# A change to a kernel

A Trainium2 kernel in raw Bass. Each change is traced through the code before it is run; then its result is given, and at the end why.

## The inputs

From the reference program:

~~~python
D_MODEL = 1024
BATCH = 1
SEQ = 512
DEPTH = 2
MEM_LEN = 256
N_EVEN = (DEPTH + 1) // 2
N_ODD = DEPTH // 2
MIX_WIDTH = D_MODEL
EPS = 1e-6
Q_BLOCK = 128
HGRN_DIM = 128
HGRN_WIDTH = MIX_WIDTH // 2
HGRN_HEADS = HGRN_WIDTH // HGRN_DIM
HGRN_CHUNK = 64
DIFF_WIDTH = MIX_WIDTH - HGRN_WIDTH
DIFF_HEADS = 4
DIFF_V_DIM = DIFF_WIDTH // DIFF_HEADS
DIFF_QK_DIM = DIFF_V_DIM // 2
FOX_WIDTH = MIX_WIDTH // 2
FOX_HEADS = 8
FOX_DIM = FOX_WIDTH // FOX_HEADS
CONV_CH = MIX_WIDTH - FOX_WIDTH
CONV_WIDTH = 31
XATTN_HEADS = 4
XATTN_DIM = D_MODEL // XATTN_HEADS
D_FF = 2816
EVEN_IN = 4 * HGRN_WIDTH + 3 * DIFF_WIDTH
EVEN_SPLITS = [HGRN_WIDTH, 2 * HGRN_WIDTH, 3 * HGRN_WIDTH, 4 * HGRN_WIDTH,
               4 * HGRN_WIDTH + DIFF_WIDTH, 4 * HGRN_WIDTH + 2 * DIFF_WIDTH]
ODD_IN = 3 * FOX_WIDTH + FOX_HEADS + 2 * CONV_CH
ODD_SPLITS = [FOX_WIDTH, 2 * FOX_WIDTH, 3 * FOX_WIDTH, 3 * FOX_WIDTH + FOX_HEADS,
              3 * FOX_WIDTH + FOX_HEADS + CONV_CH]
~~~

The reference program's inputs, by name, type and shape:

~~~text
x: float32 [1, 512, 1024]
mem: float32 [1, 256, 1024]
ffn_norm_pre: float32 [2, 2, 1024]
ffn_norm_post: float32 [2, 2, 1024]
ffn_w_gate: float32 [2, 2, 1024, 2816]
ffn_w_up: float32 [2, 2, 1024, 2816]
ffn_w_down: float32 [2, 2, 2816, 1024]
mix_norm_pre: float32 [2, 1024]
mix_norm_post: float32 [2, 1024]
even_w_in: float32 [1, 1024, 3584]
even_w_out: float32 [1, 1024, 1024]
hgrn_lb_logits: float32 [1, 512]
hgrn_norm_g: float32 [1, 512]
diff_lambda: float32 [1, 4, 64]
diff_norm_g: float32 [1, 512]
odd_w_in: float32 [1, 1024, 2568]
odd_w_out: float32 [1, 1024, 1024]
fox_f_bias: float32 [1, 8]
conv_w: float32 [1, 31, 512]
conv_b: float32 [1, 512]
conv_ln_g: float32 [1, 512]
conv_ln_b: float32 [1, 512]
xattn_norm_pre: float32 [2, 1024]
xattn_norm_post: float32 [2, 1024]
mem_norm_g: float32 [2, 1024]
xattn_w_q: float32 [2, 1024, 1024]
xattn_w_kv: float32 [2, 1024, 2048]
xattn_w_o: float32 [2, 1024, 1024]
~~~

## The kernel

This version passes the check below. Parts that the changes do not touch are left out, as marked.

~~~python
import math
from collections import Counter
import numpy as np
import concourse.bass as bass
from concourse import mybir
D = 1024
SEQ = 512
MEM = 256
FF = 2816
DEPTH = 2
assert (DEPTH + 1) // 2 == 1
P = 128
KT = D // P
# ... lines 14 to 17 left out
GC = 512
PK = 2
RAW_SLOTS = 4
SPLIT_SLOTS = 4
# ... lines 22 to 34 left out
MEM_G, HGRN_G, DIFF_G, CONV_B, LN_G, LN_B, CONV_TAPS = 64, 80, 84, 88, 92, 96, 100
# ... lines 36 to 47 left out
def stages():
    out = []
    def ffn(l, j):
        for n, (_, ng) in enumerate(FF_GROUPS):
            out.append(("gate_up", l, (j, n), ng, KT // PK))
            if n < len(FF_GROUPS) - 1:
                out.append(("quads", l, (j, n), 1, len(quad_pieces())))
            else:
                out.append(("down", l, (j, n), 2, ng))
    for l in range(DEPTH):
        ffn(l, 0)
        out.append(("even_in", l, None, 7, 4) if l % 2 == 0 else ("odd_in", l, None, 6, 4))
        late = l % 2
        out.append(("kv", l, None, KV_GROUPS - late, 2))
        out.append(("mix_out", l, "late_kv" if late else None, 2, 4))
        out.append(("xq", l, None, 2, 4))
        out.append(("xo", l, None, 2, 4))
# ... lines 65 to 73 left out
def build(nc, A, out):
    f32, f32r, bf16, i8 = mybir.dt.float32, mybir.dt.float32r, mybir.dt.bfloat16, mybir.dt.int8
    ALU, ACT, AX = mybir.AluOpType, mybir.ActivationFunctionType, mybir.AxisListType
    MUL, ADD, SUB = ALU.mult, ALU.add, ALU.subtract
# ... lines 78 to 80 left out
    def place(name, shape, dt=f32, at=None, size=FLOAT):
        n = (int(np.prod(shape[1:])) * size + 31) // 32 * 32
        if at is None:
            at = top[0]
            top[0] += n
        assert at + n <= nc.sbuf_usable_end, (name, at + n - nc.sbuf_usable_end)
        return nc.alloc_sbuf_tensor_at(name, shape, dt, offset=at)
# ... lines 88 to 95 left out
    raw = place("raw", [P, RAW_SLOTS, PK, GC])
    whi = place("whi", [P, SPLIT_SLOTS, PK, GC], f32r)
    wlo = place("wlo", [P, SPLIT_SLOTS, PK, GC], f32r)
# ... lines 99 to 106 left out
    ones = place("ones", [P, P])
# ... lines 108 to 111 left out
    result_squares = place("result_squares", [P, TT, 2])
    h_squares = place("h_squares", [P, TT])
    var_in = place("var_in", [P, TT])
    rstd_in = place("rstd_in", [P, TT])
    rstd_in_hi = place("rstd_in_hi", [P, TT], f32r)
    rstd_in_lo = place("rstd_in_lo", [P, TT], f32r)
    ident_r = place("ident_r", [P, P], f32r)
# ... lines 119 to 124 stand in the diff
    head_sel = place("head_sel", [FOX_HEADS, FOX_HEADS, P], f32r)
    ident_bf = place("ident_bf", [P, P], bf16, size=2)
    causal_neg = place("causal_neg", [P, P], bf16, size=2)
    level_mask = place("level_mask", [P, len(LEVELS) + 1, P], i8, size=1)
    top[0] = (top[0] + 511) // 512 * 512
    w_at = top[0]
    at = lambda n: w_at + n * FLOAT
# ... lines 132 to 193 left out
    PS = nc.alloc_psum_tensor("ps", [P, 8, 512], f32)
    flat = lambda t: t.rearrange("p a b -> p (a b)")
    paired = lambda t: t.rearrange("p (a b) n -> p a (b n)", b=2)
    blocks_of = lambda b0, b1: PS[:, b0:b1, :].rearrange("p a (b j) -> p (a b) j", j=P)
    def sem(name):
        return nc.alloc_semaphore(name)
    x_loaded = [sem("first_half_loaded"), sem("second_half_loaded")]
    mem_loaded, rows_loaded, rest_loaded, small_loaded, stored = map(sem, (
# ... lines 202 to 207 stand in the diff
        "consts_ready", "tables_ready", "vec_ready", "rest_ready", "mem_squared", "mem_scaled", "memT_ready", "lam_exp"))
    transposed, x_transposed, post_gain_loaded, post_gain_used = map(sem, (
        "transposed", "x_transposed", "post_gain_loaded", "post_gain_used"))
    h_ready, xhi_ready, xlo_ready, m_hi_ready, m_lo_ready = map(sem, (
        "h_ready", "xhi_ready", "xlo_ready", "m_hi_ready", "m_lo_ready"))
    h_squared, ring_squared, ring_summed = map(sem, ("h_squared", "ring_squared", "ring_summed"))
    var_ready, rstd_ready, rstd_in_split, mean_ready, spread_ready, spread_used = map(sem, (
        "var_ready", "rstd_ready", "rstd_in_split", "mean_ready", "spread_ready", "spread_used"))
    gate_scaled, up_scaled, gate_silu, product_ready, sums_ready, mid_hi_ready, mid_lo_ready = map(sem, (
        "gate_scaled", "up_scaled", "gate_silu", "product_ready", "sums_ready", "mid_hi_ready", "mid_lo_ready"))
    w11_loaded, w12_loaded, w21_loaded, combined, product_done, product_read, product_copied = map(sem, (
        "w11_loaded", "w12_loaded", "w21_loaded", "combined", "product_done", "product_read", "product_copied"))
    tile_done, y_ready, y_squared, proj_ready, v_ready, y_mixed = map(sem, (
        "tile_done", "y_ready", "y_squared", "proj_ready", "v_ready", "y_mixed"))
    scores_ready, negmax_ready, exp_done, probs_ready = map(sem, (
        "scores_ready", "negmax_ready", "exp_done", "probs_ready"))
    probsT_ready, probsT_copied, o_ready, o_copied = map(sem, (
        "probsT_ready", "probsT_copied", "o_ready", "o_copied"))
    head_scaled, kv_copied, recip_ready = sem("head_scaled"), sem("kv_copied"), sem("recip_ready")
    half_read = sem("half_read")
    squares_added = sem("squares_added")
    pT_hi_ready, pT_lo_ready, xv_hi_ready, xv_lo_ready = map(sem, (
        "pT_hi_ready", "pT_lo_ready", "xv_hi_ready", "xv_lo_ready"))
    xk_hi_ready, xk_lo_ready, xq_hi_ready, xq_lo_ready = map(sem, (
        "xk_hi_ready", "xk_lo_ready", "xq_hi_ready", "xq_lo_ready"))
    softplus_ready, level_diff, level_exp, level_ready, level_scores, level_merged = map(sem, (
        "softplus_ready", "level_diff", "level_exp", "level_ready", "level_scores", "level_merged"))
    decay_ready, cross_ready, cross_scores, cross_copied, cum_ready, cum_hi_ready, cum_lo_ready = map(sem, (
        "decay_ready", "cross_ready", "cross_scores", "cross_copied", "cum_ready", "cum_hi_ready", "cum_lo_ready"))
    sigmoid_ready, conv_ready, conv_added, conv_summed, conv_centred, conv_scaled = map(sem, (
        "sigmoid_ready", "conv_ready", "conv_added", "conv_summed", "conv_centred", "conv_scaled"))
    y_silu, cv_scaled = sem("y_silu"), sem("cv_scaled")
    input_var_ready, input_rstd_ready, rows_scaled = map(sem, ("input_var_ready", "input_rstd_ready", "rows_scaled"))
    STAGES = stages()
# ... lines 242 to 253 left out
    def straight(kind, ng):
        return A_GROUPS if kind == "even_in" else ng
    def group_pieces(kind, g, n, arg=None):
        return 1 if kind == "odd_in" and ODD_COLS[g][0] == "c_f" else \
            n + 2 if arg == "late_kv" and g == 0 else n
    total_pieces = sum(group_pieces(kind, g, n, arg) for kind, _, arg, ng, n in STAGES for g in range(ng))
# ... lines 260 to 262 left out
        return kind in ("even_in", "odd_in", "xq") or (kind == "gate_up" and arg[1] == 0)
# ... lines 264 to 266 left out
    def ends_sublayer(kind, arg):
        return kind in ("mix_out", "xo", "down")
    def post_gain_rows(kind, l, arg):
        if kind == "down":
            return A["ffn_norm_post"][l, arg[0]:arg[0] + 1]
        return A["mix_norm_post" if kind == "mix_out" else "xattn_norm_post"][l:l + 1]
    def post_scale(kind):
        return 2.0 if kind == "down" else 1.0
    def scaled_rows(kind, l, arg):
        return kind == "gate_up" and (l, arg[0]) != (0, 0)
    def opens_scaled(n_stage):
        return n_stage + 1 < len(STAGES) and STAGES[n_stage + 1][0] == "gate_up"
    def opens(n_stage):
        return n_stage + 1 < len(STAGES)
# ... lines 281 to 284 left out
    raw_of, raw_split, passes = [], [], []
    for kind, _, arg, ng, n in STAGES:
        if kind != "quads":
            for _ in range(sum(group_pieces(kind, g, n, arg) for g in range(ng))):
                raw_of.append(len(raw_split))
                raw_split.append(len(raw_of) - 1)
            continue
        place_of = lambda name, q: len(raw_of) + piece_of(quad_units().index((name, q)))
        passes.append((len(raw_of), len(raw_split), FF_GROUPS[arg[1]][0]))
        raw_split += [place_of("B22", min(q + 1, QUADS - 1)) for q in range(0, QUADS, 2)]
        raw_of += [None] * n
    pass_of = {base: k for k, (base, _, _) in enumerate(passes)}
    units_at = {base + i: (k, units) for k, (base, _, _) in enumerate(passes) for i, units in enumerate(quad_pieces())}
# ... lines 298 to 302 left out
    def product_out(k, name):
        pairs = sum(opening(i) for i in range(k))
# ... lines 305 to 316 left out
    def sum_made(k, name, q):
        return len(SUMS) * k + 1 + SUMS.index(name if name == "T1" else name + (" late" if q == QUADS - 1 else " early"))
    def loaded_corners(k):
        return 16 * QUADS * (k + 1)
    def mid_number(l, j, g):
        return N_FF * (2 * l + j) + g
    def unit_source(k, name, q):
        first_raw = passes[k][1]
# ... lines 325 to 330 stand in the diff
            for i in range(group_pieces(kind, g, n, arg)):
                gated = kind == "gate_up" or from_h(kind, arg)
                first = gain_of(kind, l, arg) if gated else None
                wide = column_name(kind, g) == "c_f"
                piece_gain.append(None if not gated else [first + k for k in range(KT)] if wide else
                                  [first + PK * i + k for k in range(PK)])
    assert len(piece_gain) == total_pieces
    def piece_rows(t, slot, n):
        return t[:, slot].rearrange("p a (b n) -> p (a b) n", n=PK * GC // n)
    class Engine:
# ... lines 341 to 356 left out
        def group_done(self):
            self.eng.wait_ge(pieces_used, self.piece + SPLIT_SLOTS)
# ... lines 359 to 365 left out
    def _(sp):
# ... lines 367 to 381 left out
        def load(n, halves):
            slot = n % RAW_SLOTS
            if n >= RAW_SLOTS:
                sp.wait_ge(lo_made, raw_split[n - RAW_SLOTS] + 1 + RAW_SLOTS)
            for dst, src in halves(slot):
                sp.dma_start(dst, src).then_inc(raw_full[slot], 16)
        def load_corners(k, l, j, corners=range(3)):
            base, _, q0 = passes[k]
# ... lines 390 to 392 left out
            else:
                sp.wait_ge(lo_made, passes[k - 1][0] + len(quad_pieces()) + RAW_SLOTS)
                if q0 == 0:
                    sp.wait_ge(pieces_used, base - 4 * FF_GROUPS[0][1] + 1 + SPLIT_SLOTS)
# ... lines 397 to 401 left out
        def last_corner(w, k0, n):
            def halves(slot):
                for i in range(n):
                    yield raw[:, slot, i, :], w[k0 + 2 * i * P:k0 + (2 * i + 1) * P, GC:D]
            def columns_of(slot):
                for i in range(2):
                    c = slice(i * 256, (i + 1) * 256)
                    yield raw[:, slot, 0, c], w[k0:k0 + P, GC + i * 256:GC + (i + 1) * 256]
            return halves if n == 2 else columns_of
        def two_rows(w, k0, c0):
            def halves(slot):
                for i in range(2):
                    yield raw[:, slot, i, :], w[(k0 + i) * P:(k0 + i + 1) * P, c0:c0 + GC]
            return halves
        def gate_and_up(l, j, kp, c0):
            def halves(slot):
                for i, name in enumerate(("ffn_w_gate", "ffn_w_up")):
                    w = A[name][l, j].rearrange("(k p) n -> p k n", p=P)
                    yield raw[:, slot, :, i * 256:(i + 1) * 256], w[:, 2 * kp:2 * kp + 2, bass.ds(c0, 256)]
            return halves
        def four_rows(w, k0, c0):
            def halves(slot):
                dst = raw[:, slot].rearrange("p a (b n) -> p (a b) n", n=256)
# ... lines 425 to 428 left out
        def forget_rows(w, c0):
            def halves(slot):
                dst = raw[:, slot].rearrange("p a (b n) -> p (a b) n", n=P)
# ... lines 432 to 436 left out
        for kind, l, arg, ng, np_ in STAGES:
            first_piece = piece
            if kind == "gate_up":
                j, n = arg
                g0 = FF_GROUPS[n][0]
                for g in range(ng):
                    for kp in range(4):
# ... lines 444 to 447 left out
                        if loads == RAW_SLOTS:
# ... lines 449 to 451 left out
                        if piece and piece + 4 * ng in pass_of and g == (2 if n == 0 else 1) and kp < 3:
                            load_corners(pass_of[piece + 4 * ng], l, j, (kp,))
                    if g == ng - 1 and not piece:
                        load_corners(0, l, j)
                piece += 4 * ng
                continue
            if kind == "quads":
# ... lines 459 to 463 left out
                piece += np_
                continue
            for g in range(ng):
                for n_piece in range(group_pieces(kind, g, np_, arg)):
# ... lines 468 to 471 left out
                    elif kind == "down":
                        j, n = arg
                        src = two_rows(A["ffn_w_down"][l, j], 2 * FF_GROUPS[n][0] + 2 * kp, g * GC)
                    elif kind == "kv":
                        src = four_rows(A["xattn_w_kv"][l], 4 * kp, g * 256)
                    elif kind == "even_in":
                        src = two_rows(A["even_w_in"][l // 2], 2 * kp, EVEN_COLS[g][1])
                    elif kind == "odd_in":
# ... lines 480 to 489 left out
            if ends_sublayer(kind, arg):
                sp.wait_ge(pieces_used, first_piece + 1 + SPLIT_SLOTS)
# ... lines 492 to 495 left out
        assert piece == total_pieces
# ... lines 497 to 502 left out
    def _(pool):
# ... lines 504 to 510 left out
        E.run(g.memset(ones[:], 1.0))
# ... lines 512 to 549 left out
        for n_stage, (kind, l, arg, ng, np_) in enumerate(STAGES):
            base_piece = E.piece
            E.piece += sum(group_pieces(kind, g_, np_, arg) for g_ in range(ng))
            if from_h(kind, arg) and not scaled_rows(kind, l, arg):
                power(TT, 0, rstd_in, var_in)
            if base_piece == 0:
                power(MT, 8)
            if kind == "even_in":
                make_tables()
                power(16)
                for _ in range(4):
# ... lines 561 to 563 left out
            elif kind == "odd_in":
                E.await_(conv_ready)
                for c in range(1, CONV_T):
                    E.await_(conv_ready)
                    if c > 1:
                        E.own()
                    E.run(g.tensor_tensor(ring[:, 0, :], conv[:, 0, :] if c == 1 else ring[:, 0, :], conv[:, c, :],
                                          ADD), conv_added)
# ... lines 572 to 578 stand in the diff
                input_power(1)
                power(1, 2)
                power(1, 3)
                input_power(2)
                input_power(3)
            elif ends_sublayer(kind, arg):
                for t in range(TT):
                    power(1, t)
    @block.scalar
    def _(act):
        E = Engine(act, scalar_step)
        a = nc.scalar.activation
        def split(n):
            slot = n % SPLIT_SLOTS
            if raw_of[n] is None:
                split_units(n, slot)
                return
            from_slot = raw_of[n] % RAW_SLOTS
# ... lines 597 to 602 stand in the diff
            hi, full = piece_rows(whi, slot, len(gains)), piece_rows(raw, from_slot, len(gains))
            for k, c in enumerate(gains):
                last = a(hi[:, k, :], full[:, k, :], ACT.Copy, scale=vec[:, c:c + 1])
            last.then_inc(hi_made, 1)
        def split_units(n, slot):
            k, units = units_at[n]
            _, first_raw, _ = passes[k]
            for i, (name, q) in enumerate(units):
                if name == "B11":
                    act.wait_ge(w11_loaded, loaded_corners(k))
                elif name == "B21":
                    act.wait_ge(w21_loaded, loaded_corners(k))
                elif name == "B22":
                    at_raw = first_raw + q // 2
                    act.wait_ge(raw_full[at_raw % RAW_SLOTS], 32 * (at_raw // RAW_SLOTS + 1))
# ... lines 618 to 621 left out
                last = a(whi[:, slot, i, :], unit_source(k, name, q), ACT.Copy)
            last.then_inc(hi_made, 1)
        def split_next():
            if E.piece + LOOKAHEAD < total_pieces:
                split(E.piece + LOOKAHEAD)
            E.piece += 1
        def open_hi(t, bank, bs=(0, 1)):
            for b in bs:
                E.await_(x_transposed)
                E.run(a(xhi[:, 4 * b:4 * b + 4, tile(t)], x_unit(bank, t, b), ACT.Copy), xhi_ready)
        def square_h(t, scratch):
            E.run(a(scratch, h[:, t, :], ACT.Square, scale=1.0 / math.sqrt(D), accum_out=h_squares[:, t:t + 1]), h_squared)
        def square_result(kind, bank, t, g):
            src = PS[:, bank + t, :]
            if kind == "down":
# ... lines 637 to 641 left out
            E.run(a(y_scratch[:, n % 2, :], src, ACT.Square, scale=post_scale(kind) / math.sqrt(D),
                    accum_out=result_squares[:, t, g:g + 1]), y_squared)
        def square_tile(kind, bank, t, done):
            if t == TT - 1:
                act.wait_ge(pieces_used, done)
            elif kind != "down":
                E.await_(tile_done)
            square_result(kind, bank, t, 1)
        def close_sublayer(kind, n, n_stage):
            first, second = 4 * (E.group % 2), 4 * ((E.group + 1) % 2)
            done = E.piece + SPLIT_SLOTS
            split_next()
            if kind != "down":
# ... lines 655 to 657 left out
            for _ in range(n - 4):
                split_next()
            E.group += 2
            if kind == "down":
# ... lines 662 to 666 left out
            if not opens(n_stage):
# ... lines 668 to 670 left out
            def scale_rows(t):
                E.await_(input_rstd_ready)
                E.run(a(y_rows[:, t, :], h[:, t, :], ACT.Copy, scale=rstd_in[:, t:t + 1]), rows_scaled)
            if opens_scaled(n_stage):
# ... lines 675 to 719 left out
        def input_hi(k, ready=None):
            if ready is not None:
                E.await_(ready)
            E.run(a(xhi[:, k, :], y[:, k, :], ACT.Copy), xhi_ready)
        softplus_last = [None]
        def softplus_step(n):
# ... lines 726 to 729 left out
            elif n == 1:
                E.run(a(soft[:], soft[:], ACT.Exp, scale=-1.0))
            elif n == 2:
                E.run(a(soft[:], soft[:], ACT.Ln, bias=ones[:, 0:1]), softplus_ready)
            if n < 3:
                softplus_last[0] = E.last
        def memory_input(l, ks=range(KT)):
            for k in ks:
                E.run(a(m_hi[l % 2][:, k, :], memT[:, k, :], ACT.Copy,
                        scale=vec[:, MEM_G + l * KT + k:MEM_G + l * KT + k + 1]), m_hi_ready)
# ... lines 740 to 751 left out
        def normalize_fox(i):
            E.await_(recip_ready)
            nk = (i % TT + 1) * P
            for m in range(2):
                part = fox_probs[0][:, i % 2, m, 0:nk]
                E.run(a(part, part, ACT.Copy, scale=recip[:, i % 2, m:m + 1]), probs_ready)
        def copy_kv(l, g):
            k = x_k[l % 2][:, 2 * g:2 * g + 2, :] if g < 4 else x_v[l % 2][:, :, (g - 4) * 256:(g - 3) * 256]
            E.run(a(k, PS[:, 7, :].rearrange("p (a n) -> p a n", n=256), ACT.Copy), kv_copied)
        def attention(n_steps, n_blocks, o_copy, exponents, probsT, meanwhile=None, kv_layer=None, started=False,
# ... lines 762 to 764 left out
            for i in range(n_steps + 2):
# ... lines 766 to 769 left out
                if i >= 2:
                    E.await_(o_ready)
                    dst, src = o_copy(i - 2)
                    E.run(a(dst, src, ACT.Copy), o_copied)
                if 1 <= i <= n_steps:
# ... lines 775 to 778 left out
                    E.run(a(probsT[:, 0:n, :], blocks_of(4, 6)[:, 0:n, :], ACT.Copy), probsT_copied)
                if normalize is not None and 2 <= i < n_steps:
                    normalize(i)
                if kv_layer is not None and i - 1 in kv_at and kv_at.index(i - 1) % 2 == 1:
                    n = kv_at.index(i - 1)
                    act.wait_ge(pieces_used, base + n + 1 + SPLIT_SLOTS)
# ... lines 785 to 799 left out
        assert r == MEM_G
# ... lines 801 to 825 left out
        for n_stage, (kind, l, arg, ng, np_) in enumerate(STAGES):
            base_piece = E.piece
# ... lines 828 to 830 left out
            if kind == "gate_up":
                for g in range(ng):
# ... lines 833 to 846 left out
                    if arg[1] == len(FF_GROUPS) - 1:
                        act.wait_ge(product_ready, mids)
                        a(plain_hi[:, 2 * g:2 * g + 2, :], paired(mid[:, 4:8, :]), ACT.Copy).then_inc(mid_hi_ready, 2)
                        continue
                    sums += 1
                    if g == ng - 1:
                        split_next()
                    act.wait_ge(product_ready, mids)
                    a(mid_hi[:, g, 4:7, :], mid[:, 4:7, :], ACT.Copy).then_inc(mid_hi_ready, 1)
                    if g == ng - 1:
                        split_next()
                    act.wait_ge(sums_ready, sums)
                    a(mid_hi[:, g, 0:4, :], mid[:, 0:4, :], ACT.Copy).then_inc(mid_hi_ready, 1)
                E.made[mid_hi_ready.name] = 2 * mids
                E.last = (mid_hi_ready, 2 * mids)
                E.group += ng
                continue
            if kind == "quads":
                k = pass_of[base_piece - 2]
                def copy(name):
                    if opening(k):
                        src, dst, done = product_at(k, name, E.group)
                        if done is None:
                            act.wait_ge(pieces_used, passes[k][0] + len(quad_pieces()) + SPLIT_SLOTS)
                        else:
                            act.wait_ge(product_done, DONE * k + done)
                        E.run(a(dst, src, ACT.Copy), product_copied)
# ... lines 874 to 889 left out
            for g in range(straight(kind, ng)):
                bank = 4 * (E.group % 2)
                if ends_sublayer(kind, arg) and g == 1:
                    close_sublayer(kind, np_, n_stage)
                    continue
                for kp in range(3 if arg == "late_kv" else 0, group_pieces(kind, g, np_, arg)):
# ... lines 896 to 905 left out
                    if kind == "xq" and g == 0 and 1 <= kp <= MT:
                        act.wait_ge(kv_copied, KV_GROUPS * (l + 1))
                        E.run(a(xv_hi[l % 2][:, kp - 1, :], x_v[l % 2][:, kp - 1, :], ACT.Copy), xv_hi_ready)
                    if kind == "xq" and g == 0 and kp == MT + 1:
                        E.run(a(xk_hi[:], x_k[l % 2][:, 0:TT, :], ACT.Copy), xk_hi_ready)
# ... lines 911 to 921 left out
                if ends_sublayer(kind, arg):
                    continue
                if name in TOKEN_MAJOR:
                    dst = {"a_i": a_v, "b_v": b_v, "c_v": c_v}[name]
                    E.group_done()
                    for t in range(TT):
                        if name == "c_v" and t % 2:
                            continue
                        E.run(a(dst[:, t, :], PS[:, bank + t, :], ACT.Copy, scale=rstd_in[:, t:t + 1]), v_ready)
# ... lines 931 to 933 left out
                else:
                    E.await_(proj_ready)
                    if name == "a_f":
                        E.run(a(a_k[:], a_b[:], ACT.Sigmoid, scale=-1.0))
                    elif name == "a_g":
                        E.run(a(a_g[:], a_g[:], ACT.Silu))
                    elif name == "d_g":
                        E.run(a(sg[:], sg[:], ACT.Sigmoid), sigmoid_ready)
                    elif kind == "xq" and g == 0:
                        for n in (slice(0, 2), slice(2, 4)):
                            E.run(a(xq_hi[:, n, :], x_q[l % 2][:, n, :], ACT.Copy), xq_hi_ready)
                    elif name == "c_f":
                        E.run(a(c_z[:, 1, :], c_z[:, 0, :], ACT.Abs))
                        E.own()
                        E.run(a(c_z[:, 1, :], c_z[:, 1, :], ACT.Exp, scale=-1.0))
                        E.own()
                        E.run(a(c_z[:, 1, :], c_z[:, 1, :], ACT.Ln, bias=ones[0:FOX_HEADS, 0:1]), softplus_ready)
                        E.await_(cum_ready)
                        E.run(a(cum_hi[:], c_z[:, 0, :], ACT.Copy), cum_hi_ready)
                E.group += 1
            if kind == "even_in":
# ... lines 955 to 966 left out
                E.run(a(lv[:, 0, :], flat(a_b[:]), ACT.Exp), decay_ready)
# ... lines 968 to 976 left out
                for t in range(TT):
                    E.run(a(b_v[:, t, :], PS[:, b_bank + t, :], ACT.Copy, scale=rstd_in[:, t:t + 1]), v_ready)
                E.release_banks()
                E.group += 1
                def copy_cross(pair):
                    E.await_(cross_scores)
                    for n in range(2):
                        E.run(a(cross[:, CROSS_SLOT[2 * pair + n], 0:6, :],
                                blocks_of(3 * pair, 3 * pair + 3)[:, 6 * n:6 * n + 6, :], ACT.Copy), cross_copied)
                def copy_o(hd):
                    E.await_(o_ready)
                    E.run(a(y[:, hd, :], PS[:, O_BANK[hd], :], ACT.Copy), o_copied)
# ... lines 989 to 1013 left out
            if kind == "odd_in":
# ... lines 1015 to 1027 left out
                for c in range(CONV_T):
                    E.await_(conv_scaled)
                    E.run(a(conv[:, c, :], conv[:, c, :], ACT.Silu, scale=vec[:, LN_G + c:LN_G + c + 1],
                            bias=vec[:, LN_B + c:LN_B + c + 1]), y_silu)
                    E.own()
                    E.run(a(xhi[:, 4 + c, :], conv[:, c, :], ACT.Copy), xhi_ready)
                act.wait_ge(pieces_used, E.piece + 1 + SPLIT_SLOTS)
                copy_kv(l, KV_GROUPS - 1)
            if kind == "xq":
                o0 = E.seen[o_ready.name]
                def output_hi(n):
                    b, m = divmod(n, 2)
                    E.await_(o_ready)
                    E.run(a(xhi[:, 4 * (b // 2) + 2 * m:4 * (b // 2) + 2 * m + 2, TOKENS[b % 2]],
                            PS[:, 6 + m, :].rearrange("p (a j) -> p a j", j=HALF), ACT.Copy), xhi_ready)
                for i in range(8):
# ... lines 1044 to 1048 left out
                    E.run(a(pT_hi[l % 2][:, i // 2 % 2, :, i % 2 * P:(i % 2 + 1) * P],
                            blocks_of(4, 6)[:, 4 * (i % 2):4 * (i % 2) + 4, :], ACT.Copy), pT_hi_ready)
                    if i + 2 < 8:
                        exponents(i + 2)
                for n in range(5, 8):
                    output_hi(n)
    @block.vector
    def _(dve):
        E = Engine(dve, vector_step)
# ... lines 1058 to 1063 stand in the diff
                for i, (name, q) in enumerate(units):
                    last = v.tensor_tensor(wlo[:, slot, i, :], unit_source(k, name, q), whi[:, slot, i, :].bitcast(f32), SUB)
                last.then_inc(lo_made, 1)
                return
            from_slot = raw_of[n] % RAW_SLOTS
            gains = piece_gain[n]
            if gains is None:
                v.tensor_tensor(flat(wlo[:, slot]), flat(raw[:, from_slot]), flat(whi[:, slot]).bitcast(f32),
                                SUB).then_inc(lo_made, 1)
                return
            lo, hi, full = [piece_rows(t, at_slot, len(gains)) for t, at_slot in ((wlo, slot), (whi, slot), (raw, from_slot))]
# ... lines 1075 to 1077 left out
            last.then_inc(lo_made, 1)
        def split_next():
            if E.piece + LOOKAHEAD < total_pieces:
                split(E.piece + LOOKAHEAD)
            E.piece += 1
        def variance(src, n, cols):
            E.run(v.tensor_scalar(var[:, 0:cols], src, 1.0 / n, EPS, MUL, ADD), var_ready)
# ... lines 1085 to 1097 left out
        def input_variance():
            E.await_(h_squared, TT)
            E.run(v.tensor_scalar(var_in[:], h_squares[:], EPS, None, ADD), var_ready)
# ... lines 1101 to 1112 left out
        def reads_of(k, group):
            def read(name):
                src, dst, done = product_at(k, name, group)
                if done is None:
                    dve.wait_ge(pieces_used, passes[k][0] + len(quad_pieces()) + SPLIT_SLOTS)
# ... lines 1118 to 1121 left out
                elif E.made[product_read.name]:
                    dve.wait_ge(product_read, E.made[product_read.name])
                E.run(v.tensor_tensor(dst, src, dst, ADD), product_read)
            return lambda name: None if opening(k) and name in COPIES else read(name)
        late = QUADS - 1
        def t1_sums(k):
            dve.wait_ge(w11_loaded, loaded_corners(k))
            dve.wait_ge(w12_loaded, loaded_corners(k))
            E.run(v.tensor_tensor(flat(w12[:]), flat(w12[:]), flat(w11[:]), SUB), combined)
        def t2_sums(k, q0, n):
            base, first_raw, _ = passes[k]
            at_raw = first_raw + q0 // 2
            dve.wait_ge(lo_made, base + piece_of(quad_units().index(("T1", q0 + n - 1))) + 1 + RAW_SLOTS)
            dve.wait_ge(combined, len(SUMS) * k + 1)
            dve.wait_ge(raw_full[at_raw % RAW_SLOTS], 32 * (at_raw // RAW_SLOTS + 1))
            E.run(v.tensor_tensor(w12[:, q0:q0 + n, :], raw[:, at_raw % RAW_SLOTS, 0:n, :], w12[:, q0:q0 + n, :], SUB), combined)
        def t3_sums(k, q0, n):
            dve.wait_ge(lo_made, passes[k][0] + piece_of(quad_units().index(("B11", q0 + n - 1))) + 1 + RAW_SLOTS)
            dve.wait_ge(combined, sum_made(k, "T2", q0))
            E.run(v.tensor_tensor(w11[:, q0:q0 + n, :], w12[:, q0:q0 + n, :], w11[:, q0:q0 + n, :], SUB), combined)
        def t4_sums(k, q0, n):
            dve.wait_ge(lo_made, passes[k][0] + piece_of(quad_units().index(("B21", q0 + n - 1))) + 1 + RAW_SLOTS)
            E.run(v.tensor_tensor(w21[:, q0:q0 + n, :], w21[:, q0:q0 + n, :], w12[:, q0:q0 + n, :], SUB), combined)
        def quads(k):
# ... lines 1146 to 1175 left out
        def close_sublayer(kind, n, n_stage):
            first, second = 4 * (E.group % 2), 4 * ((E.group + 1) % 2)
            done = E.piece + SPLIT_SLOTS
            def add(t, g, bank):
                y_tile = y_rows[:, t, columns(g)]
                E.run(v.tensor_tensor(y_tile, PS[:, bank + t, :], y_tile, ADD), y_ready)
            def result_variance(t):
                E.await_(y_squared)
                E.run(v.scalar_tensor_tensor(out=var[:, t:t + 1], in0=result_squares[:, t, 0:1],
                                             scalar=EPS * post_scale(kind) ** 2, in1=result_squares[:, t, 1:2],
                                             op0=ADD, op1=ADD), var_ready)
            def gained(t, g, bank):
                y_tile = y_rows[:, t, columns(g)]
                src = y_tile if kind == "down" else PS[:, bank + t, :]
# ... lines 1190 to 1196 left out
            def add_second(t):
                if kind != "down":
# ... lines 1199 to 1205 left out
            def weigh(t):
                result_variance(t)
                made = gained(t, 1, second)
                if kind != "down":
# ... lines 1210 to 1214 left out
            def update(t, made, parts=1):
                dve.wait_ge(*made)
                E.await_(rstd_ready)
                for n_part in range(parts):
                    part = h[:, t, n_part * D // parts:(n_part + 1) * D // parts]
                    E.run(v.scalar_tensor_tensor(out=part, in0=y_rows[:, t, n_part * D // parts:(n_part + 1) * D // parts],
                                                 scalar=rstd[:, t:t + 1], in1=part, op0=MUL, op1=ADD), h_ready)
            if kind == "down":
# ... lines 1223 to 1233 left out
            if kind != "down":
                E.release_banks()
                E.group += 1
            for _ in range(n - 4):
                split_next()
            if kind != "down":
                E.seen[tile_done.name] += TT - 1
            if not opens(n_stage):
# ... lines 1242 to 1249 left out
            def row_variance(t):
                E.await_(h_squared)
                E.run(v.tensor_scalar(var_in[:, t:t + 1], h_squares[:, t:t + 1], EPS, None, ADD), input_var_ready)
            if opens_scaled(n_stage):
# ... lines 1254 to 1293 left out
        def softmax_of(nk_of, differential, probs, reciprocal_only=False):
# ... lines 1295 to 1298 left out
            def normalize(i):
# ... lines 1300 to 1306 left out
                if differential:
                    E.run(v.tensor_scalar(p1, p1, recip[:, j, 1:2], lam[:, 6:7], MUL, MUL))
                    E.own()
                    E.run(v.scalar_tensor_tensor(out=p0, in0=p0, scalar=recip[:, j, 0:1], in1=p1,
                                                 op0=MUL, op1=ADD), probs_ready)
# ... lines 1312 to 1333 left out
        dve.wait_ge(consts_ready, 1).then_inc(lo_made, RAW_SLOTS)
# ... lines 1335 to 1344 left out
        def lambda_sums():
# ... lines 1346 to 1348 left out
            E.run(v.tensor_reduce(out=lam[:, 0:2], in_=lam_in[:, 0:4:2, :], axis=AX.X, op=ADD), lam_exp)
        def memory_variance():
            E.await_(mem_squared, 3)
            E.run(v.tensor_scalar(var[:, 8:8 + MT], lam[:, 4:6], 1.0 / D, EPS, MUL, ADD), var_ready)
            E.run(v.tensor_tensor(lam[:, 7:8], lam[:, 3:4], lam[:, 2:3], SUB))
            E.own()
            E.run(v.tensor_scalar(lam[:, 6:7], lam[:, 7:8], -LAM_INIT, None, ADD))
# ... lines 1356 to 1360 left out
        def memory_copy(bank):
            E.await_(transposed)
            E.run(v.tensor_copy(memT[:].rearrange("p a b -> p (a b)"), flat(PS[:, bank:bank + 4, :])), memT_ready)
# ... lines 1364 to 1396 left out
        for n_stage, (kind, l, arg, ng, np_) in enumerate(STAGES):
            base_piece = E.piece
# ... lines 1399 to 1483 left out
            for g in range(straight(kind, ng)):
# ... lines 1485 to 1559 left out
                else:
# ... lines 1561 to 1564 left out
                    scale = {"c_q": 0.125}.get(name, 0.0625 if kind == "xq" else None)
# ... lines 1566 to 1586 left out
            if kind == "even_in":
# ... lines 1588 to 1610 left out
                def level_sub(n):
                    L = LEVELS[n]
# ... lines 1613 to 1620 left out
                def level_mul(n):
                    L = LEVELS[n]
                    E.await_(level_exp)
                    dl, dr = halves(lv[:, n % 2, :], L)
                    kl, _ = halves(flat(a_k[:]), L)
                    _, qr = halves(flat(a_q[:]), L)
# ... lines 1627 to 1706 left out
            if kind == "odd_in":
# ... lines 1708 to 1719 left out
                assert next(conv_left, None) is None
                for c in range(1, CONV_T):
# ... lines 1722 to 1724 left out
                    E.run(v.tensor_tensor(ring[:, 0, :], ring[:, 0, :], ring[:, c, :], ADD), squares_added)
# ... lines 1726 to 1760 left out
    def _(pe):
# ... lines 1762 to 1767 left out
        def kv_piece(l, base, i):
            g, kp = divmod(i, 2)
            weights(base + i)
            if kp == 0:
                if g == KV_GROUPS - 1 and l % 2:
                    pass
                elif g:
# ... lines 1775 to 1778 left out
            slot = (base + i) % SPLIT_SLOTS
            wh, wl = [t[:, slot].rearrange("p a (b n) -> p (a b) n", n=256) for t in (whi, wlo)]
# ... lines 1781 to 1805 left out
        def column_sums(bank, c0, tile, start, stop):
            for t in range(TT):
                last = mm(PS[:, bank, c0 + t:c0 + t + 1], tile[:, t * P:(t + 1) * P], ones[:, 0:1],
# ... lines 1809 to 1836 left out
        def quads(k, m0):
# ... lines 1838 to 1844 left out
            def step(unit, t, block, bank, fresh, frees=False, ends=False):
# ... lines 1846 to 1849 left out
                slot, i = (base + n) % SPLIT_SLOTS, quad_pieces()[n].index((name, q))
# ... lines 1851 to 1853 left out
                opening = mm(out, hi, wlo[:, slot, i, :], start=fresh, stop=False, skip_group_check=True)
# ... lines 1855 to 1861 left out
                elif ends:
                    last.then_inc(product_done, 1)
                    held[0] = frees
                elif frees:
# ... lines 1866 to 1900 left out
        def last_group(bank, n_kp, src_hi, src_lo, ready, opens, rows):
            base, lead = E.piece, n_kp - SPLIT_SLOTS
            def piece(kp, tiles):
                weights(base + kp)
                ready(kp)
                return token_major((base + kp) % SPLIT_SLOTS, kp, n_kp, bank, src_hi, src_lo, tiles)
# ... lines 1907 to 1931 left out
        def first_group(ended, rows=False):
# ... lines 1933 to 1935 left out
            def piece(kp, toks, start=False, stop=False):
                slot = (base + kp) % SPLIT_SLOTS
                for i in range(PK):
                    k = PK * kp + i
                    for c in range(4):
                        cols = slice(c * P, (c + 1) * P)
                        last = three(PS[:, bank + c, toks], whi[:, slot, i, cols], wlo[:, slot, i, cols],
# ... lines 1943 to 1977 left out
        def attention(n_steps, scores, blocks, pv, buffers=fox_probs, meanwhile=None, kv_layer=None, kv_started=False,
                      kv_at=range(KV_PIECES)):
            probs, _ = buffers
            e0 = E.seen[exp_done.name]
            c0, o0 = E.seen[probsT_copied.name], E.seen[o_copied.name]
            for i in range(n_steps):
                bl = blocks(i)
                E.await_(probs_ready, len({m for m, _ in bl}))
# ... lines 1986 to 2002 left out
            if kv_layer is not None:
                E.piece += len(kv_at)
                E.await_(kv_copied)
            E.seen[exp_done.name] = e0 + 2 * n_steps
            E.seen[probsT_copied.name] = c0 + n_steps
            E.seen[o_copied.name] = o0 + n_steps
            pe.wait_ge(exp_done, e0 + 2 * n_steps)
# ... lines 2010 to 2015 stand in the diff
                for c in range(4):
                    cols = slice(c * P, (c + 1) * P)
                    last = three(PS[:, bank + c, 0:n], whi[:, slot, i, cols], wlo[:, slot, i, cols],
                                 src_hi[:, k, :], src_lo[:, k, :], kp + i == 0, kp == n_kp - 1 and i == PK - 1)
            return last
        def token_major(slot, kp, n_kp, bank, src_hi, src_lo, tiles):
            for i in range(PK):
                k = 2 * kp + i
                for t in tiles:
                    toks = slice(t * P, (t + 1) * P)
                    last = three(PS[:, bank + t, :], src_hi[:, k, toks], src_lo[:, k, toks],
                                 whi[:, slot, i, :], wlo[:, slot, i, :], kp + i == 0,
                                 kp == n_kp - 1 and i == PK - 1)
            return last
        def forget_gates(slot, bank):
            w = [t[:, slot].rearrange("p a (b n) -> p (a b) n", n=P) for t in (whi, wlo)]
# ... lines 2032 to 2036 left out
        pe.wait_ge(consts_ready, 1).then_inc(pieces_used, SPLIT_SLOTS)
# ... lines 2038 to 2057 left out
        for n_stage, (kind, l, arg, ng, np_) in enumerate(STAGES):
# ... lines 2059 to 2063 left out
            elif kind in ("mix_out", "xo"):
                E.seen[xlo_ready.name] += KT
            x_ready = E.seen[xlo_ready.name] - KT
            if kind == "gate_up":
                def body(base, group):
                    bank = 4 * (group % 2)
                    for kp in range(4):
                        weights(base + kp)
                        pe.wait_ge(xlo_ready, x_ready + 2 * kp + 2)
                        slot = (base + kp) % SPLIT_SLOTS
# ... lines 2074 to 2077 left out
                for q in range(ng):
# ... lines 2079 to 2091 left out
            if kind == "quads":
                quads(pass_of[E.piece], mid_number(l, arg[0], FF_GROUPS[arg[1]][0]))
                continue
            if kind == "down":
                m0 = mid_number(l, arg[0], FF_GROUPS[arg[1]][0])
            for g in range(straight(kind, ng)):
# ... lines 2098 to 2103 left out
                n_kp = group_pieces(kind, g, np_, arg)
# ... lines 2105 to 2107 left out
                if ends_sublayer(kind, arg) and g == 1:
                    if arg == "late_kv":
                        E.await_(kv_copied)
                    if kind == "down":
                        last_group(bank, n_kp, plain_hi, plain_lo,
                                   lambda kp: pe.wait_ge(mid_lo_ready, 2 * (m0 + kp + 1)), opens(n_stage), opens_scaled(n_stage))
                    else:
                        last_group(bank, n_kp, xhi, xlo, lambda kp: pe.wait_ge(xlo_ready, x_ready + 2 * kp + 2),
                                   opens(n_stage), opens_scaled(n_stage))
# ... lines 2117 to 2121 left out
                for n_piece in range(n_kp):
# ... lines 2123 to 2130 left out
                    slot = E.piece % SPLIT_SLOTS
                    if kind == "down":
# ... lines 2133 to 2187 left out
            if kind == "even_in":
# ... lines 2189 to 2192 left out
                def b_piece(p):
# ... lines 2194 to 2197 left out
                    slot = (base + p) % SPLIT_SLOTS
# ... lines 2199 to 2202 left out
                for n in range(len(LEVELS) + 1):
# ... lines 2204 to 2210 left out
                    for half in range(2):
                        if n >= 1:
                            pe.wait_ge(level_merged, 2 * n - 1 + half)
                        for b in range(8 * half, 8 * half + 8):
                            tok = slice(b * P, (b + 1) * P)
                            lhs, rhs = (lv[:, n % 2, tok],) * 2 if n < len(LEVELS) else \
                                (flat(a_k[:])[:, tok], flat(a_q[:])[:, tok])
# ... lines 2218 to 2224 left out
                assert b_bank == 4
# ... lines 2226 to 2235 left out
                def head_output(hd):
                    for i in range(TT):
                        terms = [(cross[:, CROSS_SLOT[hd], n, :], j) for n, (ii, j) in enumerate(CROSS) if ii == i]
                        terms.append((scoresT[:, 4 * hd + i, :], i))
# ... lines 2240 to 2368 left out
~~~

## The check

Each version is built for the chip and then run in the instruction-level simulator with its race detector on. The run must end, and the outputs must be finite and agree with the reference within bounds. A version can fail by a data race, a semaphore race, a deadlock, NaN or inf, wrong values, a read of memory that it has not written, or a refusal by the build. The simulator fills memory that was never written with NaN and refuses most reads of bytes that still belong to an earlier tile. The race detector takes semaphore waits and drains, with what follows from them, as order. Queue order serves between TensorE's matmuls and transposes, except in the row-tile case below; on another engine it does not order a compute instruction's write after an earlier compute instruction's read, whatever the distance. It also counts as data races, when nothing orders them, two engines on one PSUM bank and 32-partition quadrant, reads included; two matmuls from different row tiles of one tiling mode into one bank and quadrant; and two Pool instructions in which different Q7 cores both read or both write the same 16 partitions, the cores being counted from each operand's start partition. A wait on an engine's compute instruction covers its earlier compute instructions. Most reads of SBUF or PSUM bytes last written under another tensor's name are refused, padding included.

## Change 1, to the kernel above

~~~diff
--- before.py
+++ after.py
@@ -119,6 +119,7 @@
     negmax = place("negmax", [P, 2, 2])
     rowsum = place("rowsum", [P, 2, 2])
     recip = place("recip", [P, 2, 2])
+    slot_marks = place("slot_marks", [P, SPLIT_SLOTS])
     lam = place("lam", [P, 8])
     tile_decay = place("tile_decay", [P, 4, TT])
     fbias = place("fbias", [FOX_HEADS, 8])
@@ -202,6 +203,7 @@
         "mem_loaded", "rows_loaded", "rest_loaded", "small_loaded", "stored"))
     raw_full = [sem(f"raw_full{i}") for i in range(RAW_SLOTS)]
     hi_made, lo_made, pieces_used = map(sem, ("hi_made", "lo_made", "pieces_used"))
+    raw_added = [sem(f"raw_added{i}") for i in range(SPLIT_SLOTS)]
     bank_free = [sem("even_banks_free"), sem("odd_banks_free")]
     vector_step, scalar_step, pool_step = map(sem, ("vector_step", "scalar_step", "pool_step"))
     consts_ready, tables_ready, vec_ready, rest_ready, mem_squared, mem_scaled, memT_ready, lam_exp = map(sem, (
@@ -325,6 +327,14 @@
         if name == "B22":
             return raw[:, (first_raw + q // 2) % RAW_SLOTS, q % 2, :]
         return {"B11": w11, "T3": w11, "B21": w21, "T4": w21, "T1": w12, "T2": w12}[name][:, q, :]
+    by_dma = []
+    for kind, _, arg, ng, n in STAGES:
+        for g in range(ng):
+            for i in range(group_pieces(kind, g, n, arg) if kind != "quads" else n):
+                by_dma.append(kind == "down" and i % 2 == 1)
+    assert len(by_dma) == total_pieces
+    def added_before(n):
+        return sum(by_dma[m] for m in range(n % SPLIT_SLOTS, n, SPLIT_SLOTS))
     piece_gain = []
     for kind, l, arg, ng, n in STAGES:
         for g in range(ng):
@@ -572,7 +582,14 @@
                 power(TT)
                 E.made[ring_summed.name] += CONV_T
                 E.seen[ring_squared.name] += CONV_T
-            elif ends_sublayer(kind, arg) and opens_scaled(n_stage):
+            if kind == "down":
+                for g_ in range(ng):
+                    for kp in range(1, np_, 2):
+                        n = base_piece + np_ * g_ + kp
+                        slot, j = n % SPLIT_SLOTS, arg[0]
+                        pool.wait_ge(hi_made, n + 1)
+                        g.dma_start(wlo[:, slot], raw[:, raw_of[n] % RAW_SLOTS], accum_op=ADD).then_inc(raw_added[slot], 16)
+            if ends_sublayer(kind, arg) and opens_scaled(n_stage):
                 power(1, 0)
                 input_power(0)
                 power(1, 1)
@@ -597,6 +614,8 @@
             act.wait_ge(raw_full[from_slot], 32 * (raw_of[n] // RAW_SLOTS + 1))
             act.wait_ge(pieces_used, n + 1)
             gains = piece_gain[n]
+            if by_dma[n]:
+                a(flat(wlo[:, slot]), flat(raw[:, from_slot]), ACT.Copy, scale=-1.0)
             if gains is None:
                 a(flat(whi[:, slot]), flat(raw[:, from_slot]), ACT.Copy).then_inc(hi_made, 1)
                 return
@@ -1058,6 +1077,10 @@
         v = nc.vector
         def split(n):
             slot = n % SPLIT_SLOTS
+            if by_dma[n]:
+                dve.wait_ge(raw_added[slot], 16 * (added_before(n) + 1))
+                v.tensor_copy(slot_marks[:, slot:slot + 1], ones[:, 0:1]).then_inc(lo_made, 1)
+                return
             dve.wait_ge(hi_made, n + 1)
             if raw_of[n] is None:
                 k, units = units_at[n]
@@ -2010,6 +2033,8 @@
             pe.wait_ge(o_copied, o0 + n_steps)
         def weights(n):
             pe.wait_ge(lo_made, n + 1 + RAW_SLOTS)
+            if by_dma[n]:
+                pe.wait_ge(raw_added[n % SPLIT_SLOTS], 16 * (added_before(n) + 1))
         def feature_major(slot, kp, n_kp, bank, src_hi, src_lo, k_of, n=SEQ):
             for i in range(PK):
                 k = k_of(kp, i)
~~~

### Trace

**1. The hunks.**
- `slot_marks` is new: [P, 4] f32, 16 bytes rounded to 32, placed before `lam`.
- `raw_added[0..3]` are four new semaphores.
- `by_dma` and `added_before(n)` are new. They mark odd pieces of each "down" group and count earlier marked pieces with the same `n % 4`.
- Pool: for "down", it waits `hi_made >= n + 1`, then issues a DMA from `raw` into `wlo[:, slot]` with `accum_op=ADD`, adding 16 to `raw_added[slot]`. The `elif ends_sublayer...` becomes an `if`.
- ScalarE `split`: an extra Copy with scale -1.0 from `raw` to `wlo[:, slot]`, ahead of the `whi` copy.
- VectorE `split`: for marked pieces it waits `raw_added`, writes one `slot_marks` column from `ones`, and increments `lo_made`.
- TensorE `weights(n)`: an extra wait on `raw_added`.

**2. Arithmetic.** Is the result zero, being -raw + raw? The old low part was `raw - whi`. `wlo` is placed as f32r, so the ScalarE copy stores -raw rounded to f32r. `whi` receives raw rounded to the same dtype by the same engine. Rounding of opposite signs is symmetric, so `wlo` holds -hi. The DMA adds the f32 `raw`, giving raw - hi. The zero reading closes on `wlo = place("wlo", ..., f32r)`. One residue stays: if a cast rounded the source before the add, the low part would be 0. The Trainium skill puts both cast and accumulate on the GpSimd path but does not say which comes first.

**3. Legality of the DMA.** Source and destination are SBUF, each [128, 2, 512], with 4096 contiguous bytes per partition. The destination is f32r and the source f32, which is a cast. "DMA: Bandwidth & Descriptors" allows cast and accumulate from GpSimd only, and this DMA is issued by `g.dma_start` in the Pool block. No element is named twice. Partitions come from dim 0. Nothing printed refuses the combination, and TensorE's operand is still written as f32r.

**4. Piece indices.** Does Pool name the same pieces as `by_dma`? `group_pieces("down", g, n)` returns n. With `down` base B and np_ = n, `by_dma` marks B + n*g + i for odd i. Pool walks `base_piece + np_ * g_ + kp` for kp = 1, 3, ... If n were 5, both give B+1, B+3, B+6, B+8; if n were 4, both give B+1, B+3, B+5, B+7. Quads add n entries for their single group, so the length matches `total_pieces`. `raw_of[n]` is a number for a down piece and `piece_gain[n]` is None, so ScalarE takes the branch that increments `hi_made` once.

**5. Semaphore counts.** Take n = 4 and B = 100, as an example, with no earlier marks. Pieces 101, 103, 105, 107 use slots 1, 3, 1, 3. `added_before(101)` = 0, so the wait is 16; `added_before(105)` = 1, so the wait is 32. Can the DMA of 105 fill the count for 101? Its issue needs `hi_made >= 106`, which needs ScalarE past `wait_ge(pieces_used, 106)`. `pieces_used` starts at 4, so 106 means piece 101 was consumed, and `weights(101)` had already waited for `raw_added[1] >= 16`. Two DMAs on one slot's semaphore are never in flight together. The last pair of a stage and the first of the next obey the same rule. VectorE's wait precedes its `lo_made` increment, which TensorE also awaits, so no increment is unordered with a wait.

**6. Accesses to `wlo`.** The ScalarE write for piece n comes after `act.wait_ge(pieces_used, n + 1)`, hence after TensorE's reads of n - 4, and through TensorE's `lo_made` wait after the older writer. The DMA reads and writes the slot after `hi_made >= n + 1`. That increment sits on the `whi` copy, and a wait on an engine's compute instruction covers its earlier compute instructions, so the `wlo` copy is covered. TensorE waits for the full 16 as well as `lo_made`. The accumulate warning asks that nothing else touch the bytes meanwhile: VectorE now skips its own subtraction through `return`, so nothing does.

**7. Accesses to `raw`.** Can SP refill the raw slot while the DMA reads it? SP waits `lo_made >= raw_split[n - RAW_SLOTS] + 1 + RAW_SLOTS`. For a marked piece this increment is on VectorE's marker copy, issued after `raw_added` reached its full multiple. The full 16 means that the DMA has read and landed. ScalarE's two reads of `raw` are upstream through `hi_made`. Closed.

**8. Marker copy.** `ones` is written by Pool, and VectorE waits `consts_ready` before its first `lo_made` increment. `slot_marks` has no reader. A later write to the same column follows `raw_added` of a later piece, reached through `lo_made`, TensorE, `pieces_used`, ScalarE, `hi_made` and Pool. That chain orders the writes. VectorE no longer waits for `hi_made` directly on these pieces, but gets it through Pool, and later pieces wait for it again.

**9. Does Pool close a cycle?** Pool's queue now sits in the split path. In the down stage its DMAs stand ahead of `power(1, 0)`. The last DMA needs the last marked down piece split. `power(1, 0)` needs result variances, hence products over all pieces of the second group. `last_group` has `lead = n_kp - SPLIT_SLOTS`, so the final four pieces can be resident together before any tile ends. In `close_sublayer` ScalarE does one `split_next()` and then n - 4 more before its later work. The LOOKAHEAD constant is left out; at 3, those n - 3 calls reach exactly the last down piece. No rstd from Pool is needed for that.

Before the first down stage, Pool has the `power` calls at the opening of gate_up, plus `power(MT, 8)` at piece 0. The latter waits for VectorE's memory variance, whose call is among left-out lines. If it stood after VectorE's first down split, there would be a cycle. The printed lines place no such call there, and later FFNs have only the preceding sublayer's powers ahead of them, whose inputs VectorE makes earlier.

**10. The `elif` turned `if`.** "even_in" and "odd_in" do not satisfy `ends_sublayer`, so they still run no closing powers. "down" runs its DMAs and then one of the two closing branches, as before. "mix_out" and "xo" are unaffected. `g_` leaves the engine name `g` intact.

**11. Space and semaphores.** `slot_marks` adds 32 bytes before `top[0]` is rounded to 512, so growth is 0 or 512 bytes; the total cannot be formed. The printed semaphores number 110 before the change, below the 256 on the core, of which some are reserved, so four more likely fit.

**12. Weighing.** Every chain traced closes. The riskiest new access is the accumulating DMA on `wlo` with `raw` as source; it is closed by `pool.wait_ge(hi_made, n + 1)` before and the full `raw_added` multiple ahead of `lo_made` after. Residual risks are the rounding order of the casting accumulate, a build refusal of it, and the hidden position of the memory variance. The forecast is a pass.

Verdict before the run: it passes the check (chance of passing: 66 in 100).

### Result

The version passed the check. It also gave the right result on a Trainium2 chip.

## Why change 1 passed

A near version failed with a semaphore race:

~~~text
SemaphoreRace: DVE (I-5274) increments semaphore 112:lo_made from 71 to 72 and is not ordered after SP (I-344)'s wait for it >= 70, which can be met by DVE (I-5271) (incremented it to 70) and also by this update: on hardware the wait may pass after either.
~~~

From that version to this one:

~~~diff
--- before.py
+++ after.py
@@ -120,4 +120,5 @@
     rowsum = place("rowsum", [P, 2, 2])
     recip = place("recip", [P, 2, 2])
+    slot_marks = place("slot_marks", [P, SPLIT_SLOTS])
     lam = place("lam", [P, 8])
     tile_decay = place("tile_decay", [P, 4, TT])
@@ -1078,5 +1079,6 @@
             slot = n % SPLIT_SLOTS
             if by_dma[n]:
-                dve.wait_ge(raw_added[slot], 16 * (added_before(n) + 1)).then_inc(lo_made, 1)
+                dve.wait_ge(raw_added[slot], 16 * (added_before(n) + 1))
+                v.tensor_copy(slot_marks[:, slot:slot + 1], ones[:, 0:1]).then_inc(lo_made, 1)
                 return
             dve.wait_ge(hi_made, n + 1)
~~~

The risk is the count in `lo_made`. SP reuses a `raw` slot and TensorE reads `wlo` once that count reaches a value, so the value must mean that all earlier pieces are finished.

For ordinary pieces the increment sits on a VectorE subtraction. For marked pieces the near version put it on the wait itself: `dve.wait_ge(raw_added[slot], ...).then_inc(lo_made, 1)`. Such a wait is a sequencer instruction. The PSUM page states the deciding rule: the sequencer waits only until earlier instructions are dispatched, so its increment is no completion signal for them. It can land while an earlier subtraction is in flight, and then a total of 70 need not mean the same pieces.

The message shows this: I-5274 (71 to 72) is not ordered after SP's wait for 70, which I-5271 should meet. I-5274 is likely such a wait; the message does not name the kind.

This version moves the increment to `v.tensor_copy(slot_marks[:, slot:slot + 1], ones[:, 0:1])`. That is an engine instruction on a strict FIFO queue, behind the `raw_added` wait, and its increment fires on completion. Its result is never read.

The passing `dve.wait_ge(consts_ready, 1).then_inc(lo_made, RAW_SLOTS)` has the same form, but it likely has no earlier `lo_made` increment in flight. The chip gave the right result for this version; the near version on a chip was not run.

The trace in hindsight. The forecast was right. Steps 5 to 7 closed the DMA's ordering, but the deciding point, which kind of instruction carries the `lo_made` increment, was never argued. Step 5's "so no increment is unordered with a wait" holds for `raw_added`, which that step traces, but does not extend to `lo_made`: in the near version too the `raw_added` wait precedes the `lo_made` increment and TensorE awaits it, yet `lo_made` raced. Step 7 noted the marker copy without saying why a copy is needed. Step 5's counts (16, 32, 106) and step 4's indices recount correctly. The result settles step 2's rounding order as harmless within the bounds, step 3's build doubt and step 9's cycle doubt. Step 9 rested on an assumed LOOKAHEAD of 3 and on the unseen place of the memory variance.

To carry over. When a counting semaphore is raised partly by compute instructions and a change adds an increment for work done elsewhere, check that it rides on an engine instruction of the same queue, or comes behind a wait or an explicit drain that covers that engine's earlier increments, since an increment on a bare wait can overtake an earlier instruction still in flight.
